# A change to a kernel

A Trainium2 kernel in raw Bass. Each change is traced through the code before it is run; then its result is given, and at the end why.

## The inputs

From the reference program:

~~~python
D_MODEL = 1024
BATCH = 1
SEQ = 256
DEPTH = 1
SSD_EXPAND = 2
D_INNER = SSD_EXPAND * D_MODEL
SSD_HEAD_DIM = 64
SSD_HEADS = D_INNER // SSD_HEAD_DIM
SSD_GROUPS = 8
SSD_STATE = 128
SSD_CONV = 5
SSD_CHUNK = 128
CONV_DIM = D_INNER + 2 * SSD_GROUPS * SSD_STATE
ATTN_HEAD_DIM = 64
ATTN_Q_HEADS = D_MODEL // ATTN_HEAD_DIM
ATTN_KV_HEADS = 4
ATTN_WIDTH = ATTN_Q_HEADS * ATTN_HEAD_DIM
KV_WIDTH = ATTN_KV_HEADS * ATTN_HEAD_DIM
WINDOW = 128
BLOCK = 128
N_BUCKETS = 32
MAX_DISTANCE = 128
D_FF = 4 * D_MODEL
EPS = 1e-6
IN_SPLITS = (D_INNER, CONV_DIM, 2 * SSD_HEADS, ATTN_WIDTH, KV_WIDTH, KV_WIDTH, 2 * D_MODEL)
N_IN = sum(IN_SPLITS)
GRID_W = 64
N_HEADS = 8
HEAD_DIM = 64
ATTN_WIDTH_2 = N_HEADS * HEAD_DIM
CONV_WIDTH = D_MODEL // 2
CONV_K = 3
WIN_ROWS_MAX = 8
WIN_COLS = 16
Q_COL_BLOCK = 16
KEY_COL_SPAN = 32
D_FF_2 = 4 * D_MODEL
NEG_INF = -1e30
PROJ_SPLITS = [ATTN_WIDTH_2, ATTN_WIDTH_2, ATTN_WIDTH_2, CONV_WIDTH, CONV_WIDTH, CONV_WIDTH, D_MODEL]
def setup_inputs(seed=0):
    out = dict(first_inputs(seed))
    for name, value in second_inputs(seed + 1).items():
        if name != "x":
            out[name + "_2"] = value
    return out
def setup_inputs(seed=0):
    import zlib
    import numpy as np
    out = dict(_drawn_inputs(seed))
    spreads = {}
    factors = {'attn_sink': 8.0,
     'norm1_g_2': 4.884,
     'q_norm_g_2': 64.0,
     'k_norm_g_2': 64.0,
     'norm2_g_2': 35.408,
     'rpb_2': 8.0}
    for name, (base, spread) in spreads.items():
        noise = np.random.default_rng([zlib.crc32(name.encode()), seed]).standard_normal(out[name].shape)
        drawn = base * np.exp(spread * noise) if base else spread * noise
        out[name] = __import__('jax').numpy.asarray(drawn.astype(out[name].dtype))
    for name, factor in factors.items():
        out[name] = (out[name] * factor).astype(out[name].dtype)
    return out
~~~

## The kernel

This version passes the check below. Parts that the changes do not touch are left out, as marked.

~~~python
import math
from contextlib import ExitStack
import concourse.bass as bass
from concourse import mybir
F32 = mybir.dt.float32
F32R = mybir.dt.float32r
I32 = mybir.dt.int32
ALU = mybir.AluOpType
ACT = mybir.ActivationFunctionType
AX_X = mybir.AxisListType.X
P = 128
TOK = 256
RT = TOK // P
D = 1024
# ... lines 15 to 32 left out
HEADS2 = 8
RPB_ROWS, RPB_COLS = 15, 31
GRID_W = 64
XROW2 = TOK + 2
RAW_RING = 3
# ... lines 38 to 43 stand in the diff
S_XBC = 7
S_Z = 23
S_GATE = 31
S_AO = 39
S_SO = 43
# ... lines 49 to 51 left out
S_Q2 = 87
# ... lines 53 to 96 left out
def build(nc, w_stream, w_dt, x_in, params_in, table_in, onehot_in, gate_bias_in, post_in, rpb_in,
# ... lines 98 to 100 left out
    with ctx:
        base = (nc.sbuf_base + 31) // 32 * 32
        def at(name, shape, offset, dt=F32):
            return nc.alloc_sbuf_tensor_at(name, shape, dt, offset=base + offset)
        raw = [at(f"raw{i}", [P, PIECE], 8192 * i) for i in range(RAW_RING)]
        w_hi = [at(f"w_hi{i}", [P, PIECE], 24576 + 8192 * i, F32R) for i in range(SPLIT_RING)]
        w_lo = [at(f"w_lo{i}", [P, PIECE], 49152 + 8192 * i, F32R) for i in range(SPLIT_RING)]
# ... lines 108 to 139 left out
        ssq = scratch("ssq", [P, 4])
        root = scratch("root", [P, 2])
        rstd = scratch("rstd", [P, 2])
# ... lines 143 to 149 left out
        ht_hi = at("ht_hi", [P, 8, TOK], 83968, F32R)
        ht_lo = at("ht_lo", [P, 8, TOK], 92160, F32R)
        ot_hi = at("ot_hi", [P, 8, TOK], 100352, F32R)
        ot_lo = at("ot_lo", [P, 8, TOK], 108544, F32R)
        x = at("x", [P, RT, D], 100352)
        g_post = at("g_post", [P, 2, D], 108544)
        bc = at("bc", [P, 16, TOK], 116736)
        btok = at("btok", [P, RT, 1024], 133120)
        conv_in = [at(f"conv_in{i}", [P, 4, XROW], 141376 + 8256 * i) for i in range(2)]
        conv_acc = [at(f"conv_acc{i}", [P, 4, TOK], 141376 + 8256 * i + 4160) for i in range(2)]
        xtok = at("xtok", [P, RT, D_INNER], 159584)
# ... lines 161 to 166 stand in the diff
        v_tok = at("v_tok", [P, RT, 256], 210784)
        logit1 = [at(f"logit1_{i}", [P, 4, TOK], 116736 + 4096 * i) for i in range(2)]
        prob_t1 = [at(f"prob_t1_{i}", [P, RT, 4, P], 124928 + 4096 * i) for i in range(2)]
        onehot = at("onehot", [33, REL_W], 133120)
# ... lines 171 to 173 left out
        gates = at("gates", [P, RT, 2 * D], 192352)
        decay = [[at(f"decay{i}_{c}", [P, PER_GROUP, P], 141376 + 4096 * i + 2048 * c) for c in range(RT)]
# ... lines 176 to 210 left out
        gates2 = at("gates2", [P, RT, 2 * D], 194624)
        o2_hi = at("o2_hi", [P, 4, TOK], 108544, F32R)
        o2_lo = at("o2_lo", [P, 4, TOK], 112640, F32R)
        scale_wide = at("scale_wide", [P, RT, P], 198656)
        scale_row = at("scale_row", [P, 2, TOK], 199680)
        ps = ctx.enter_context(nc.psum_tensor("ps", [P, 8, 512], F32))
        def sem(name):
# ... lines 218 to 223 stand in the diff
        x_landed = [sem(f"x_landed{r}") for r in range(RT)]
        first_params_landed, params_landed, rel_landed = (
            sem("first_params_landed"), sem("params_landed"), sem("rel_landed"))
        row_one, rel_saved, bias1_landed = sem("row_one"), sem("rel_saved"), sem("bias1_landed")
        pads_zero, a_ready = sem("pads_zero"), sem("a_ready")
        ssq_ready, meansq_ready, root_ready = sem("ssq_ready"), sem("meansq_ready"), sem("root_ready")
        hn_ready, turned_hi, x_ready = sem("hn_ready"), sem("turned_hi"), sem("x_ready")
        dt_neg, dt_exp, adt_ready, state_scaled = sem("dt_neg"), sem("dt_exp"), sem("adt_ready"), sem("state_scaled")
        negmax_ready, exp_ready, prob_ready, ot_hi_ready = (
            sem("negmax_ready"), sem("exp_ready"), sem("prob_ready"), sem("ot_hi_ready"))
        conv_tap0, conv_tapped, conv_silu = sem("conv_tap0"), sem("conv_tapped"), sem("conv_silu")
        inverse_ready, ndt_ready = sem("inverse_ready"), sem("ndt_ready")
        decay_scaled, far_ready, x_state_ready = sem("decay_scaled"), sem("far_ready"), sem("x_state_ready")
        pool_chain = sem("pool_chain")
        adt_wide_ready, cum_hi_ready, tables_ready, cum_s_ready = (
            sem("adt_wide_ready"), sem("cum_hi_ready"), sem("tables_ready"), sem("cum_s_ready"))
        gated, gsq_ready, gmean_ready, groot_ready, y_normed = (
            sem("gated"), sem("gsq_ready"), sem("gmean_ready"), sem("groot_ready"), sem("y_normed"))
        gate_bias_landed, gate_bias_rest, gate_ready = (
            sem("gate_bias_landed"), sem("gate_bias_rest"), sem("gate_ready"))
        mixed_ready, post_landed = sem("mixed_ready"), sem("post_landed")
        square_ready, ff_hi_ready, ff_ready = (
            sem("square_ready"), sem("ff_hi_ready"), sem("ff_ready"))
        bias2_landed, bias2_masked = sem("bias2_landed"), sem("bias2_masked")
        hsum_ready, hmean_ready, hroot_ready, qk_normed = (
            sem("hsum_ready"), sem("hmean_ready"), sem("hroot_ready"), sem("qk_normed"))
        tap2_ready, conv2_ready, co_hi_ready, co_ready = (
            sem("tap2_ready"), sem("conv2_ready"), sem("co_hi_ready"), sem("co_ready"))
        scale_ready, wide_ready = sem("scale_ready"), sem("wide_ready")
        out_saved = sem("out_saved")
        uses, fills, where = [0] * 8, [0] * 8, {}
        def ready(eng, key):
            eng.wait_ge(*where[key][2])
        def emptied(eng, key):
            eng.wait_ge(drained[where[key][0]], where[key][1] + 1)
        def drain_of(key):
            return drained[where[key][0]], 1
# ... lines 261 to 264 left out
        def _(pe):
            def claim(key, b):
                if uses[b]:
                    pe.wait_ge(drained[b], uses[b])
                where[key] = [b, uses[b], None]
                uses[b] += 1
            def fill_of(key):
                b = where[key][0]
                fills[b] += 1
                where[key][2] = (filled[b], fills[b])
                return filled[b], 1
            def three(o, act_hi, act_lo, hi, lo, weights_still, first, last):
                pairs = ([(hi, act_hi), (hi, act_lo), (lo, act_hi)] if weights_still
                         else [(act_hi, hi), (act_hi, lo), (act_lo, hi)])
                for n, (still, moving) in enumerate(pairs):
                    ins = pe.matmul(o, still, moving, start=first and n == 0, stop=last and n == 2,
                                    skip_group_check=True)
                return ins
# ... lines 283 to 289 stand in the diff
            def stream_hi_first(s):
                name, form, chunk, part, opens, closes = slots[s]
                hi, lo = w_hi[s % SPLIT_RING], w_lo[s % SPLIT_RING]
                turned_first, key = hi_first[name]
                bank0 = 2 * pair[0]
                if opens:
                    claim((name, chunk, 0), bank0), claim((name, chunk, 1), bank0 + 1)
                if form == "tok":
                    regions = [(h, True, ps[:, bank0 + h, :], slice(h * P, h * P + P), slice(0, 512))
                               for h in range(2)]
                else:
                    regions = [(h, i == 0, ps[:, bank0 + h, i * TOK:i * TOK + TOK], slice(0, TOK),
                                slice((2 * h + i) * P, (2 * h + i) * P + P)) for h in range(2) for i in range(2)]
                def product(o, act, w, kt, tokens, cols, first, last):
                    k, c = 4 * part + kt, slice(kt * 512 + cols.start, kt * 512 + cols.stop)
                    a, b = act[:, k, tokens], w[:, c]
                    return pe.matmul(o, a if form == "tok" else b, b if form == "tok" else a, start=first, stop=last,
                                     skip_group_check=True)
                for kt in range(4):
                    if kt % 2 == 0:
                        pe.wait_ge(turned_hi, turned_first + 2 * part + kt // 2 + 1)
# ... lines 311 to 314 left out
                for h, lead, o, tokens, cols in regions:
                    for kt in range(4):
                        ins = product(o, ht_lo, hi, kt, tokens, cols, False, closes and kt == 3)
                    if closes and h == 0 and (form == "tok" or not lead):
                        ins.then_inc(*fill_of((name, chunk, 0)))
                ins.then_inc(piece_done, 1)
# ... lines 321 to 323 left out
            def stream_crossed(s, between=None):
                name, part = slots[s][0], slots[s][3]
                a_hi, a_lo = gathered[name]
                pe.wait_ge(lo_ready, s + 2)
                for r in range(RT):
                    for n in range(2):
                        b = 2 * n + r
                        for t in range(2):
                            hi, lo = split_home(s + t)
# ... lines 333 to 340 left out
                            if b == 3:
                                ins.then_inc(piece_done, 1)
                        if b < 3:
                            ins.then_inc(*fill_of((name, n, r)))
                where[(name, 1, 1)][2] = (piece_done, s + 2)
            def stream_q2(s):
                bank0 = 2 * pair[0]
                first_turned = 20
                for r in range(RT):
                    claim(("q2", 0, r), bank0 + r)
                    tokens = slice(r * P, r * P + P)
                    for part in range(2):
                        pe.wait_ge(lo_ready, s + part + 1)
                        hi, lo = split_home(s + part)
                        pe.wait_ge(turned_hi, first_turned + 2 * r + part + 1)
                        for kt in range(4):
                            for m, w in enumerate((hi, lo)):
                                pe.matmul(ps[:, bank0 + r, :], ht_hi[:, 4 * part + kt, tokens],
                                          w[:, kt * 512:kt * 512 + 512], start=part == 0 and kt == 0 and m == 0,
                                          stop=False, skip_group_check=True)
# ... lines 361 to 363 left out
                        for kt in range(4):
                            ins = pe.matmul(ps[:, bank0 + r, :], ht_lo[:, 4 * part + kt, tokens],
                                            hi[:, kt * 512:kt * 512 + 512], start=False, stop=part == 1 and kt == 3,
                                            skip_group_check=True)
                        if r:
                            ins.then_inc(piece_done, 1)
                    if r == 0:
# ... lines 371 to 376 stand in the diff
                pe.wait_ge(lo_ready, s + 1)
                if name in hi_first and chunk == 0 and form != "acc":
                    stream_hi_first(s)
                    return
                if form == "acc":
# ... lines 382 to 384 left out
                    if name in hi_first and part == 0:
                        turned_first, key = hi_first[name]
                        for n, r in tiles:
                            claim((name, n, r), 2 * n + r)
                        pe.wait_ge(turned_hi, turned_first + 1)
                        for n, r in tiles:
                            for kt in range(2):
                                cols = slice(kt * 1024 + n * 512, kt * 1024 + n * 512 + 512)
# ... lines 393 to 401 left out
                        ins.then_inc(piece_done, 1)
                        return
                    for n, r in tiles:
# ... lines 405 to 413 left out
                        if closes and b < 3:
                            ins.then_inc(*fill_of((name, n, r)))
                    ins.then_inc(piece_done, 1)
# ... lines 417 to 419 left out
                if form == "dt":
# ... lines 421 to 426 left out
                    ins.then_inc(piece_done, 1)
# ... lines 428 to 430 left out
                for half in range(2):
# ... lines 432 to 435 left out
                    regions = []
                    if form == "tok":
                        regions = [(ps[:, b, :], slice(half * P, half * P + P), slice(0, 512), False)]
                    elif form == "feat" or half == 0:
                        regions = [(ps[:, b, i * TOK:i * TOK + TOK], slice(0, TOK),
                                    slice((2 * half + i) * P, (2 * half + i) * P + P), True)
                                   for i in range(2)]
                    else:
                        regions = [(ps[:, b, r * TOK:r * TOK + TOK], slice(r * P, r * P + P),
# ... lines 445 to 451 left out
                    if half == 1:
                        ins.then_inc(piece_done, 1)
                        if closes:
                            where[key][2] = (piece_done, s + 1)
                    elif closes:
                        ins.then_inc(*fill_of(key))
# ... lines 458 to 461 left out
            def turn_pairs(name, source, count, first=0):
                for j in range(first, first + count):
# ... lines 464 to 466 left out
                    for i in range(2):
                        for r in range(RT):
                            f = (2 * j + i) * P
                            ins = pe.transpose(ps[:, b, i * TOK + r * P:i * TOK + r * P + P],
                                               source[:, r, f:f + P], ident)
                    ins.then_inc(*fill_of(key))
            def turn_rows(name, source, part_ready):
                for r in range(RT):
                    for j in range(4):
                        key = (name, j)
                        if r == 0:
                            claim(key, 4 + j)
                        part_ready(r, j)
                        for i in range(2):
                            f = (2 * j + i) * P
                            ins = pe.transpose(ps[:, 4 + j, i * TOK + r * P:i * TOK + r * P + P],
                                               source[:, r, f:f + P], ident)
                        if r:
# ... lines 485 to 492 stand in the diff
                        emptied(pe, ("wo2", q // 2, r))
                turn_rows(f"norm{j}", x_first if j == 0 else x, part_ready)
            def norm2_turn(r):
                for k in range(2):
                    key = ("norm2", r, k)
                    claim(key, 4 + 2 * r + k)
# ... lines 499 to 503 left out
                    ins.then_inc(*fill_of(key))
# ... lines 505 to 509 left out
            def scores(name, a, q_tile, k_tile):
# ... lines 511 to 513 left out
                for h in range(2):
                    for e in range(2):
# ... lines 516 to 519 left out
                        if h:
                            ins.then_inc(*fill_of((name + "s", a, e)))
            def prob_turn(name, a, half, logit):
# ... lines 523 to 531 left out
                ins.then_inc(*fill_of(key))
            def values1(a):
# ... lines 534 to 541 left out
                ins.then_inc(*fill_of(("a1o", a)))
# ... lines 543 to 570 left out
            def ssd_diagonal(g):
# ... lines 572 to 579 left out
                ins.then_inc(*fill_of(("y", g)))
            def ssd_states(g):
# ... lines 582 to 586 left out
                ins.then_inc(*fill_of(("state", g)))
            def ssd_decay(g, c):
# ... lines 589 to 591 left out
                for d in range(2):
# ... lines 593 to 596 left out
                    pe.matmul(ps[:, 5 + d, :], unit[:, :], far[:, d].unsqueeze(1).to_broadcast([P, PER_GROUP, P]),
                              start=False, stop=True).then_inc(*fill_of(key))
            def cumulate():
# ... lines 600 to 606 left out
                ins.then_inc(*fill_of("cum"))
            def ssd_cb(g):
# ... lines 609 to 612 left out
                ins.then_inc(*fill_of(("cb", g)))
            def ssd_across(g):
                emptied(pe, ("state", g))
                claim(("off", g), 7)
# ... lines 617 to 619 left out
                ins.then_inc(*fill_of(("off", g)))
            def ssd_between(s):
                if 0 <= s - 26 < GROUPS:
                    ssd_decay(s - 26, 1)
                if 0 <= s - 27 < GROUPS:
# ... lines 625 to 630 stand in the diff
                name, form, chunk, part, opens, closes = slots[s]
                if name == "ao" and opens:
                    emptied(pe, ("a1o", 7))
                if name == "so":
                    emptied(pe, ("yt", part))
                if name == "wo" and part:
                    emptied(pe, ("mix0", part + (part == 2)))
                if name == "wo2" and part:
                    emptied(pe, ("mix1", part + (part == 2)))
                if name in ("mo", "mo2"):
                    pe.wait_ge(ff_ready, part + 1 + (part == 14) + (16 if name == "mo2" else 0))
                if name == "ab2" and opens:
# ... lines 643 to 649 stand in the diff
                elif s != S_Q2 + 1 and not (name in crossed and closes):
                    stream(s, ssd_between)
                if s == 0:
                    pe.wait_ge(params_landed, 16)
                    pe.wait_ge(rel_landed, 32)
                    pe.wait_ge(row_one, 1)
                    claim("rel", 4)
                    pe.matmul(ps[0:Q_HEADS, 4, :], table[:, :], onehot[:, :], start=True,
                              stop=True).then_inc(*fill_of("rel"))
# ... lines 659 to 666 left out
                if s == S_DT + 1:
# ... lines 668 to 672 left out
                    ins.then_inc(*fill_of("dt_turn"))
# ... lines 674 to 698 left out
                if s == S_Q2 + 1:
# ... lines 700 to 703 left out
                    ins.then_inc(*fill_of("scale"))
# ... lines 705 to 731 left out
        def _(sp):
            for r in range(RT):
                sp.dma_start(x_first[:, r, :], x_in[r * P:r * P + P, :]).then_inc(x_landed[r], 16)
            sp.dma_start(params[:, 0:FIRST_PARAMS], params_in[:, 0:FIRST_PARAMS]).then_inc(first_params_landed, 16)
            for s in range(SLOTS):
                if s >= RAW_RING:
# ... lines 738 to 743 stand in the diff
                if s == 1:
                    sp.dma_start(params[:, FIRST_PARAMS:], params_in[:, FIRST_PARAMS:]).then_inc(params_landed, 16)
            for r in range(RT):
                for n in range(2):
                    emptied(sp, ("mo2", n, r))
                    sp.dma_start(out[r * P:r * P + P, n * 512:n * 512 + 512],
                                 x[:, r, n * 512:n * 512 + 512]).then_inc(out_saved, 16)
            sp.wait_ge(out_saved, 64)
# ... lines 752 to 754 left out
        def _(act):
            chain = [0]
            def link(ins):
                chain[0] += 1
                ins.then_inc(act_chain, 1)
                act.wait_ge(act_chain, chain[0])
            def split_hi(s):
                act.wait_ge(landed[s % RAW_RING], 16 * (s // RAW_RING + 1))
                if s == S_Q2 + 1:
                    act.wait_ge(piece_done, S_MO + 8)
                elif s >= SPLIT_RING:
                    act.wait_ge(piece_done, s - SPLIT_RING + 1)
                act.activation(split_home(s)[0][:, 0:width(s)], raw[s % RAW_RING][:, 0:width(s)],
                               ACT.Copy).then_inc(hi_ready, 1)
            def norm(j, source):
                for r in range(RT):
                    if j == 0:
                        act.wait_ge(x_landed[r], 16)
                        junk_out = x[:, r, :]
                    else:
                        junk_out = hn[:, r, :]
                    act.activation(junk_out, source[:, r, :], ACT.Square,
                                   accum_out=ssq[:, r:r + 1]).then_inc(ssq_ready, 1)
            def take_root(count, rows=slice(0, RT)):
                act.wait_ge(meansq_ready, count)
                act.activation(root[:, rows], rstd[:, rows], ACT.Sqrt).then_inc(root_ready, 1)
            turned = [0]
            def turned_hi_gain(name, j, dest, column):
# ... lines 783 to 787 left out
                ins.then_inc(turned_hi, 1)
# ... lines 789 to 794 left out
            def post_squares(name, r, squared, count):
                for n in range(2):
                    ready(act, (name, n, r))
                    if r:
                        act.wait_ge(ssq_ready, squared + n + 1)
                    act.activation(square_out[n][:, :], ps[:, 2 * n + r, :], ACT.Square,
                                   accum_out=ssq[:, 2 * n + r:2 * n + r + 1]).then_inc(ssq_ready, 1)
                take_root(count + r, slice(r, r + 1))
            def norm2_hi(r):
                for k in range(2):
# ... lines 805 to 810 left out
                    ins.then_inc(turned_hi, 1)
# ... lines 812 to 830 left out
            def values_hi(a):
                r, tile = a // 4, 2 * (a % 4)
                ready(act, ("a1o", a))
                act.activation(ot_hi[:, tile:tile + 2, r * P:r * P + P],
                               ps[:, 7, 0:2 * P].rearrange("p (h i) -> p h i", h=2),
                               ACT.Copy).then_inc(ot_hi_ready, 1)
            def prob_out(name, a, half, prob_t):
                key = (name + "p", a, half)
                ready(act, key)
                act.activation(prob_t[a % 2][:, :, 2 * half:2 * half + 2, :],
                               ps[:, 6 + half, :].rearrange("p (j h i) -> p j h i", j=2, h=2),
                               ACT.Copy).then_inc(*drain_of(key))
            def feed_forward(name, c):
# ... lines 844 to 847 left out
                    if c or name == "mi2":
                        act.wait_ge(ff_ready, 2 * first - 1 + half)
                    act.activation(ff_tmp[half][:, :], ps[:, bank(key), :], ACT.Relu).then_inc(*drain_of(key))
                for half in range(2):
                    act.wait_ge(square_ready, 2 * first + half + 1)
# ... lines 853 to 864 stand in the diff
                if s + AHEAD < SLOTS and s != S_Q2 - 1 and not late:
                    split_hi(s + AHEAD)
                if s == S_Q2 - 2:
                    split_hi(S_Q2 + 1)
                name, form, chunk, part, opens, closes = slots[s]
                if s == 0:
                    ready(act, "rel")
                    act.activation(rel_row[:, :], ps[0:Q_HEADS, 4, :], ACT.Copy).then_inc(*drain_of("rel"))
# ... lines 873 to 875 left out
                if name == "q" and closes:
                    for half in range(2):
                        ready(act, ("q", chunk, half))
                        f = 4 * chunk + 2 * half
                        act.activation(q_t[:, f:f + 2, ::-1],
                                       ps[:, bank(("q", chunk, half)), :].rearrange("p (a b) -> p a b", a=2),
                                       ACT.Copy).then_inc(*drain_of(("q", chunk, half)))
                if name == "kv" and closes:
                    for half, dest in enumerate((k_t, v_tok)):
                        ready(act, ("kv", 0, half))
                        act.activation(dest[:, :, :],
                                       ps[:, bank(("kv", 0, half)), :].rearrange("p (a b) -> p a b", a=2),
                                       ACT.Copy).then_inc(*drain_of(("kv", 0, half)))
# ... lines 889 to 900 left out
                if s >= 11 and (s - 11) % 2 == 0 and (s - 11) // 2 < 6:
# ... lines 902 to 907 left out
                    act.activation(dest, ps[:, 4, :], ACT.Copy).then_inc(*drain_of(("turn", c, 0)))
# ... lines 909 to 940 left out
                if s == 18:
                    ready(act, "cum")
                    act.activation(cum_hi[:, :, :], ps[:, 5, :].rearrange("p (u l) -> p u l", u=4),
                                   ACT.Copy).then_inc(cum_hi_ready, 1)
                if 0 <= s - 28 < GROUPS:
                    g = s - 28
                    act.wait_ge(gated, g + 1)
                    for c in range(RT):
                        if g or c:
                            act.wait_ge(gsq_ready, 2 * g + c)
                        act.activation(junk[:, :], xtok[:, c, g * GW:g * GW + GW], ACT.Square,
                                       accum_out=gstat[:, 0, 2 * g + c:2 * g + c + 1]).then_inc(gsq_ready, 1)
                if 0 <= s - 26 < GROUPS:
# ... lines 954 to 958 left out
                    act.activation(cb[:, :, :], ps[:, 7, 0:2 * P].rearrange("p (c l) -> p c l", c=2),
                                   ACT.Copy).then_inc(*drain_of(key))
                    decay_exps(g, 0)
                    decay_exps(g, 1)
                if 0 <= s - 27 < GROUPS:
                    key = ("state", s - 27)
                    ready(act, key)
                    act.activation(state[:, :, :], ps[:, 7, :].rearrange("p (a b) -> p a b", a=2),
                                   ACT.Copy).then_inc(*drain_of(key))
# ... lines 968 to 973 left out
                if s == 35:
                    act.wait_ge(gmean_ready, 1)
                    act.activation(gstat[:, 2, :], gstat[:, 1, :], ACT.Sqrt).then_inc(groot_ready, 1)
# ... lines 977 to 982 left out
                    for j in range(2 * (s - 36), 2 * (s - 36) + 2):
                        turned_hi_gain("yt", j, yt_hi, lambda f: ssd_gain[:, f:f + 1])
                if s == S_WO - 1:
                    mix_hi(0)
# ... lines 987 to 1008 stand in the diff
                        act.wait_ge(scale_ready, 2)
                    for r in range(RT):
                        key = (name, 0, r)
                        scale = row_scale[:, 0, r:r + 1]
                        ready(act, key)
                        link(act.activation(qk2[:, r, part_of * 512:part_of * 512 + 512],
                                            ps[:, bank(key), :], ACT.Copy, scale=scale))
                        if part_of or r:
                            act.wait_ge(hsum_ready, 2 * part_of + r)
                        act.activation(ff_tmp[0][:, :], ps[:, bank(key), :],
                                       ACT.Square, scale=scale).then_inc(*drain_of(key))
                if s == S_K2 + 1:
                    act.wait_ge(hmean_ready, 1)
                    act.activation(hstat[:, 2, :], hstat[:, 1, :], ACT.Sqrt).then_inc(hroot_ready, 1)
                if name == "v2" and closes:
                    for r in range(RT):
                        ready(act, ("v2", 0, r))
                        act.activation(v2[:, r, :], ps[:, bank(("v2", 0, r)), :],
                                       ACT.Copy, scale=row_scale[:, 0, r:r + 1]).then_inc(*drain_of(("v2", 0, r)))
                if s == 93:
                    for j in range(4):
                        key = ("qk", j)
                        ready(act, key)
                        act.activation(qk2_t[:, 2 * j:2 * j + 2, ::-1 if j < 2 else 1],
                                       ps[:, bank(key), :].rearrange("p (a b) -> p a b", a=2),
                                       ACT.Copy, scale=qk_gain[:, j // 2:j // 2 + 1]).then_inc(*drain_of(key))
                if 0 <= s - 95 < 4:
                    exps(s - 95, logit2, 8, False)
                if 0 <= s - 97 < 4:
# ... lines 1038 to 1040 left out
                    act.activation(o2_hi[:, 2 * g:2 * g + 2, r * P:r * P + P],
                                   ps[:, 7, 0:2 * P].rearrange("p (h i) -> p h i", h=2),
                                   ACT.Copy).then_inc(ot_hi_ready, 1)
# ... lines 1044 to 1051 left out
                if s == S_CH2 + 4:
                    act.wait_ge(conv2_ready, 1)
                    act.activation(co_hi[:, :, :], acc2[:, :, :], ACT.Copy).then_inc(co_hi_ready, 1)
# ... lines 1055 to 1064 left out
                    mix_hi(1)
                if s == S_MI2 - 1:
                    for j in range(4):
                        turned_hi_gain("norm3", j, ht_hi, lambda f: gain[:, 3, f:f + 1])
                if late:
# ... lines 1070 to 1076 stand in the diff
            def link(ins):
                chain[0] += 1
                ins.then_inc(dve_chain, 1)
                dve.wait_ge(dve_chain, chain[0])
            def split_lo(s):
                dve.wait_ge(hi_ready, s + 1)
                hi, lo = split_home(s)
                dve.tensor_tensor(lo[:, 0:width(s)], raw[s % RAW_RING][:, 0:width(s)], hi[:, 0:width(s)].bitcast(F32),
                                  ALU.subtract).then_inc(lo_ready, 1)
            def mean(size, out, sums_in):
                return dve.tensor_scalar(out, sums_in, 1.0 / size, EPS, ALU.mult, ALU.add)
            squares, roots, highs = [0], [0], [0]
            def root_of(wait_squares):
                squares[0] += wait_squares
                dve.wait_ge(ssq_ready, squares[0])
                mean(D, rstd[:, :], ssq[:, 0:2]).then_inc(meansq_ready, 1)
                roots[0] += 1
# ... lines 1094 to 1103 stand in the diff
                link(dve.tensor_tensor(row_scale[:, 1, :], rstd[:, :], rstd[:, :], ALU.mult))
                dve.tensor_tensor(row_scale[:, 2, :], row_scale[:, 1, :], row_scale[:, 1, :],
                                  ALU.mult).then_inc(scale_ready, 1)
            def turned_lo_gain(name, j, hi, lo, column):
                highs[0] += 1
                dve.wait_ge(turned_hi, highs[0])
                for i in range(2):
                    f = 2 * j + i
                    ins = dve.scalar_tensor_tensor(lo[:, f, :], ps[:, bank((name, j)), i * TOK:i * TOK + TOK],
                                                   column(f), hi[:, f, :].bitcast(F32),
                                                   ALU.mult, ALU.subtract)
                ins.then_inc(*drain_of((name, j)))
            def mix_lo(j):
                for q in range(4):
                    highs[0] += 1
                    dve.wait_ge(turned_hi, highs[0])
                    key = (f"mix{j}", q)
                    dve.tensor_tensor(ht_lo[:, 2 * q:2 * q + 2, :],
                                      ps[:, bank(key), :].rearrange("p (a b) -> p a b", a=2),
                                      ht_hi[:, 2 * q:2 * q + 2, :].bitcast(F32),
                                      ALU.subtract).then_inc(*drain_of(key))
            def post_norm(name, which, r):
                row = slice(r, r + 1)
                for n in range(2):
                    cols = slice(n * 512, n * 512 + 512)
                    squares[0] += 1
                    dve.wait_ge(ssq_ready, squares[0])
                    if n:
# ... lines 1132 to 1134 left out
                        mean(D, rstd[:, row], ssq[:, row]).then_inc(meansq_ready, 1)
# ... lines 1136 to 1138 left out
                dve.wait_ge(root_ready, roots[0])
# ... lines 1140 to 1142 left out
                for n in range(4):
                    cols = slice(n * 256, n * 256 + 256)
                    emptied(dve, (name, n // 2, r))
                    dve.scalar_tensor_tensor(x[:, r, cols], hn[:, r, cols], rstd[:, row],
                                             x[:, r, cols], ALU.mult, ALU.add).then_inc(x_ready, 1)
            def norm2_lo(r):
                for k in range(2):
                    highs[0] += 1
                    dve.wait_ge(turned_hi, highs[0])
# ... lines 1152 to 1278 left out
            def ssd_gate(g):
# ... lines 1280 to 1292 left out
                dve.tensor_tensor(xtok[:, :, cols], ps[:, 4, :].rearrange("p (c f) -> p c f", c=2),
                                  xtok[:, :, cols], ALU.add).then_inc(*drain_of(("y", g)))
# ... lines 1295 to 1301 left out
            def decay_tables():
                dve.wait_ge(cum_hi_ready, 1)
                dve.tensor_tensor(cum_lo[:, :, :], ps[:, 5, :].rearrange("p (u l) -> p u l", u=4),
                                  cum_hi[:, :, :].bitcast(F32), ALU.subtract).then_inc(*drain_of("cum"))
# ... lines 1306 to 1314 left out
            def feed_forward(name, c):
# ... lines 1316 to 1320 left out
                for half in range(2):
                    dve.wait_ge(ff_hi_ready, 2 * first + half + 1)
                    f = 4 * c + 2 * half
                    dve.tensor_tensor(ff_lo[:, f:f + 2, :], ff_tmp[half][:, :].rearrange("p (a b) -> p a b", a=2),
                                      ff_hi[:, f:f + 2, :].bitcast(F32), ALU.subtract).then_inc(ff_ready, 1)
            def mix(j, dest, first, second):
                for r in range(RT):
                    for n in range(2):
                        a = dest[:, r, n * 512:n * 512 + 512]
                        b = dest[:, r, D + n * 512:D + n * 512 + 512]
# ... lines 1331 to 1336 left out
                        dve.tensor_tensor(a, a, b, ALU.add).then_inc(mixed_ready, 1)
            def gate_first(name, dest, half):
                for n in range(2):
                    for r in range(RT):
                        ready(dve, (name, n, r))
# ... lines 1342 to 1351 stand in the diff
                if s + AHEAD < SLOTS and s != S_Q2 - 1 and not late:
                    split_lo(s + AHEAD)
                if s == S_Q2 - 2:
                    split_lo(S_Q2 + 1)
                name, form, chunk, part, opens, closes = slots[s]
# ... lines 1357 to 1536 left out
                if s == S_CH2 + 4:
                    dve.wait_ge(co_hi_ready, 1)
                    dve.tensor_tensor(co_lo[:, :, :], acc2[:, :, :], co_hi[:, :, :].bitcast(F32),
                                      ALU.subtract).then_inc(co_ready, 1)
# ... lines 1541 to 1548 left out
                if s == S_MI2 - 1:
                    add_residual("wo2")
                    for j in range(4):
                        turned_lo_gain("norm3", j, ht_hi, ht_lo, lambda f: gain[:, 3, f:f + 1])
# ... lines 1553 to 1556 left out
                if late:
                    split_lo(s + AHEAD)
        @block.gpsimd
        def _(pool):
            chain = [0]
            def link(ins):
# ... lines 1563 to 1568 stand in the diff
            pool.wait_ge(row_one, 1)
            for i in range(2):
                for edge in (0, PAD + TOK):
                    ins = pool.memset(conv_in[i][:, :, edge:edge + PAD], 0.0)
# ... lines 1573 to 1587 left out
            def decay_rows(g):
                if g >= 2:
                    ready(pool, ("decay", g - 2, 1, 0))
                pool.tensor_scalar(cum_s[g % 2][:, :, :], cum[:, :, :], quad[:, 10 + g:11 + g],
                                   quad[:, 18 + g:19 + g], ALU.mult, ALU.add).then_inc(cum_s_ready, 1)
# ... lines 1593 to 1649 left out
def packed(inputs):
# ... lines 1651 to 1680 left out
    at = np.arange(P)
    k, l = at[:, None], at[None, :]
    col = GRID_W - 1 - at % GRID_W
# ... lines 1684 to 1730 left out
~~~

## The check

Each version is built for the chip and then run in the instruction-level simulator with its race detector on. The run must end, and the outputs must be finite and agree with the reference within bounds. A version can fail by a data race, a semaphore race, a deadlock, NaN or inf, wrong values, a read of memory that it has not written, or a refusal by the build. The simulator fills memory that was never written with NaN and refuses most reads of bytes that still belong to an earlier tile.

## Change 1, to the kernel above

~~~diff
--- before.py
+++ after.py
@@ -38,6 +38,7 @@
 SPLIT_RING = 3
 AHEAD = 2
 PIECE = 2048
+WARM = 12
 S_Q = 0
 S_DT = 4
 S_KV = 5
@@ -161,6 +162,7 @@
         dtw = at("dtw", [P, 6, RT, 2 * HEADS], 159584)
         dt_feat = at("dt_feat", [P, TOK], 162656)
         x_first = at("x_first", [P, RT, D], 116736)
+        warm = at("warm", [P, 512], 133120, F32R)
         bias1 = at("bias1", [P, Q_HEADS, BIAS_W], 175968)
         q_t = at("q_t", [P, 8, TOK], 200544)
         k_t = at("k_t", [P, 2, TOK], 208736)
@@ -218,6 +220,8 @@
             return ctx.enter_context(nc.semaphore(name))
         landed = [sem(f"piece_landed{i}") for i in range(RAW_RING)]
         hi_ready, lo_ready, piece_done = sem("hi_ready"), sem("lo_ready"), sem("piece_done")
+        half_landed, half_hi, half_lo = sem("half_landed"), sem("half_hi"), sem("half_lo")
+        warm_ready = sem("warm_ready")
         filled = [sem(f"bank_filled{b}") for b in range(8)]
         drained = [sem(f"bank_drained{b}") for b in range(8)]
         act_chain, dve_chain = sem("act_chain"), sem("dve_chain")
@@ -283,7 +287,7 @@
             gathered = {"ao": (ot_hi, ot_lo), "so": (yt_hi, yt_lo), "wo": (ht_hi, ht_lo),
                         "mo": (ff_hi, ff_lo), "ab2": (o2_hi, o2_lo), "cv2": (co_hi, co_lo),
                         "wo2": (ht_hi, ht_lo), "mo2": (ff_hi, ff_lo)}
-            hi_first = {"q": (0, "norm0"), "wo": (12, "mix0"), "mi": (16, "norm1"),
+            hi_first = {"wo": (12, "mix0"), "mi": (16, "norm1"),
                         "wo2": (24, "mix1"), "mi2": (28, "norm3")}
             crossed = ("wo", "mo", "wo2", "mo2")
             pair = [0]
@@ -371,6 +375,44 @@
                         ins.then_inc(*fill_of(("q2", 0, 0)))
                 where[("q2", 0, 1)][2] = (piece_done, s + 2)
                 pair[0] ^= 1
+            def stream_first(s):
+                hi, lo = w_hi[s], w_lo[s]
+                if s == 0:
+                    claim(("q", 0, 0), 0), claim(("q", 0, 1), 1)
+                regions = [(h, i, ps[:, h, i * TOK:i * TOK + TOK], (2 * h + i) * P) for h in range(2) for i in range(2)]
+                for pair_of in range(2):
+                    kts = (2 * pair_of, 2 * pair_of + 1)
+                    if s == 0 and pair_of == 0:
+                        pe.wait_ge(half_hi, 1)
+                    else:
+                        pe.wait_ge(hi_ready, s + 1)
+                    pe.wait_ge(turned_hi, 2 * s + pair_of + 1)
+                    for kt in kts:
+                        for h, i, o, col in regions:
+                            c = kt * 512 + col
+                            pe.matmul(o, hi[:, c:c + P], ht_hi[:, 4 * s + kt, :], start=s == 0 and i == 0 and kt == 0,
+                                      stop=False, skip_group_check=True)
+                    if s == 0 and pair_of == 0:
+                        pe.wait_ge(half_lo, 1)
+                    else:
+                        pe.wait_ge(lo_ready, s + 1)
+                    for kt in kts:
+                        for h, i, o, col in regions:
+                            c = kt * 512 + col
+                            pe.matmul(o, lo[:, c:c + P], ht_hi[:, 4 * s + kt, :], start=False, stop=False,
+                                      skip_group_check=True)
+                    emptied(pe, ("norm0", 2 * s + pair_of))
+                    for h, i, o, col in regions:
+                        for kt in kts:
+                            c = kt * 512 + col
+                            ins = pe.matmul(o, hi[:, c:c + P], ht_lo[:, 4 * s + kt, :], start=False,
+                                            stop=s == 1 and pair_of == 1, skip_group_check=True)
+                        if s == 1 and pair_of == 1 and h == 0 and i == 1:
+                            ins.then_inc(*fill_of(("q", 0, 0)))
+                ins.then_inc(piece_done, 1)
+                if s == 1:
+                    where[("q", 0, 1)][2] = (piece_done, 2)
+                    pair[0] ^= 1
             def stream(s, between=None):
                 name, form, chunk, part, opens, closes = slots[s]
                 hi, lo = w_hi[s % SPLIT_RING], w_lo[s % SPLIT_RING]
@@ -485,8 +527,8 @@
                             ins.then_inc(*fill_of(key))
             def norm_turn(j):
                 def part_ready(r, q):
-                    if j == 0 and q == 0:
-                        pe.wait_ge(hn_ready, r + 1)
+                    if j == 0 and q % 2 == 0:
+                        pe.wait_ge(hn_ready, 2 * r + q // 2 + 1)
                     if j == 1:
                         pe.wait_ge(x_ready, 4 * r + q + 1)
                     if j == 3 and q % 2 == 0:
@@ -625,6 +667,9 @@
                     ssd_states(s - 27)
                     ssd_diagonal(s - 27)
                     ssd_across(s - 27)
+            pe.wait_ge(warm_ready, 1)
+            for _ in range(WARM):
+                pe.matmul(ps[:, 3, :], warm[:, 0:P], warm[:, :], start=True, stop=True)
             pe.wait_ge(first_params_landed, 16)
             norm_turn(0)
             for s in range(SLOTS):
@@ -643,7 +688,9 @@
                     emptied(pe, ("a2o", 3))
                 if name == "cv2" and opens:
                     pe.wait_ge(co_ready, 1)
-                if s == S_Q2:
+                if s < 2:
+                    stream_first(s)
+                elif s == S_Q2:
                     stream_q2(s)
                 elif name in crossed and s + 1 < SLOTS and slots[s + 1][0] == name and slots[s + 1][5]:
                     stream_crossed(s, (lambda: norm2_turn(0)) if name == "mo" else None)
@@ -738,6 +785,9 @@
                     sp.wait_ge(lo_ready, s - RAW_RING + 1)
                 if s == S_DT:
                     sp.dma_start(raw[s % RAW_RING][:, 0:512], w_dt).then_inc(landed[s % RAW_RING], 16)
+                elif s == 0:
+                    sp.dma_start(raw[0][:, 0:1024], w_stream[0][:, 0:1024]).then_inc(half_landed, 16)
+                    sp.dma_start(raw[0][:, 1024:], w_stream[0][:, 1024:]).then_inc(landed[0], 16)
                 else:
                     sp.dma_start(raw[s % RAW_RING][:, :], w_stream[piece_of[s]]).then_inc(
                         landed[s % RAW_RING], 16)
@@ -853,12 +903,22 @@
                     act.activation(ff_hi[:, 4 * c + 2 * half:4 * c + 2 * half + 2, :],
                                    ff_tmp[half][:, :].rearrange("p (a b) -> p a b", a=2),
                                    ACT.Copy).then_inc(ff_hi_ready, 1)
-            norm(0, x_first)
-            take_root(1)
-            split_hi(0)
+            act.preload_act_table(ACT.Sqrt)
+            act.wait_ge(x_landed[0], 16)
+            act.activation(x[:, 0, 0:512], x_first[:, 0, 0:512], ACT.Square,
+                           accum_out=ssq[:, 0:1]).then_inc(ssq_ready, 1)
+            take_root(1, slice(0, 1))
+            act.wait_ge(x_landed[1], 16)
+            act.activation(x[:, 1, :], x_first[:, 1, :], ACT.Square, accum_out=ssq[:, 1:2]).then_inc(ssq_ready, 1)
+            take_root(2, slice(1, 2))
+            act.wait_ge(half_landed, 16)
+            act.activation(w_hi[0][:, 0:1024], raw[0][:, 0:1024], ACT.Copy).then_inc(half_hi, 1)
             act.wait_ge(first_params_landed, 16)
             for j in range(4):
                 turned_hi_gain("norm0", j, ht_hi, lambda f: gain[:, 0, f:f + 1])
+                if j == 0:
+                    act.wait_ge(landed[0], 16)
+                    act.activation(w_hi[0][:, 1024:], raw[0][:, 1024:], ACT.Copy).then_inc(hi_ready, 1)
             split_hi(1)
             for s in range(SLOTS):
                 late = s in (S_MI - 1, S_MI2 - 1)
@@ -987,22 +1047,22 @@
                 if s == S_MI - 1:
                     act.preload_act_table(ACT.Sqrt)
                     for r in range(RT):
-                        post_squares("wo", r, 2, 2)
+                        post_squares("wo", r, 2, 3)
                     for j in range(4):
                         turned_hi_gain("norm1", j, ht_hi, lambda f: gain[:, 1, f:f + 1])
                 if s == S_MI:
                     norm(1, x)
-                    take_root(4)
+                    take_root(5)
                 if name in ("mi", "mi2") and closes:
                     feed_forward(name, chunk)
                 if s == S_Q2 - 1:
                     act.preload_act_table(ACT.Sqrt)
                     for r in range(RT):
-                        post_squares("mo", r, 8, 5)
+                        post_squares("mo", r, 8, 6)
                         norm2_hi(r)
                 if s == S_Q2:
                     norm(2, x)
-                    take_root(7)
+                    take_root(8)
                 if name in ("q2", "k2") and closes:
                     part_of = 0 if name == "q2" else 1
                     if part_of == 0:
@@ -1070,7 +1130,7 @@
                     split_hi(s + AHEAD)
                 if s == S_MI2:
                     norm(3, x)
-                    take_root(8)
+                    take_root(9)
         @block.vector
         def _(dve):
             chain = [0]
@@ -1094,10 +1154,24 @@
                 dve.wait_ge(root_ready, roots[0])
                 link(dve.reciprocal(rstd[:, :], root[:, :]))
             def norm_first(source):
-                root_of(2)
+                dve.wait_ge(x_landed[0], 16)
+                dve.tensor_tensor_reduce(x[:, 0, 512:], source[:, 0, 512:], source[:, 0, 512:], 1.0, 0.0,
+                                         ALU.mult, ALU.add, ssq[:, 2:3]).then_inc(dve_chain, 1)
+                chain[0] += 1
                 for r in range(RT):
-                    dve.tensor_scalar(source[:, r, :], source[:, r, :], rstd[:, r:r + 1], None,
-                                      ALU.mult).then_inc(hn_ready, 1)
+                    row = slice(r, r + 1)
+                    squares[0] += 1
+                    dve.wait_ge(ssq_ready, squares[0])
+                    if r == 0:
+                        dve.wait_ge(dve_chain, chain[0])
+                        link(dve.tensor_tensor(ssq[:, row], ssq[:, row], ssq[:, 2:3], ALU.add))
+                    mean(D, rstd[:, row], ssq[:, row]).then_inc(meansq_ready, 1)
+                    roots[0] += 1
+                    dve.wait_ge(root_ready, roots[0])
+                    link(dve.reciprocal(rstd[:, row], root[:, row]))
+                    for half in range(2):
+                        v = source[:, r, half * 512:half * 512 + 512]
+                        dve.tensor_scalar(v, v, rstd[:, row], None, ALU.mult).then_inc(hn_ready, 1)
             def norm_scale():
                 root_of(2)
                 link(dve.tensor_copy(row_scale[:, 0, :], rstd[:, :]))
@@ -1342,10 +1416,16 @@
                         v = dest[:, r, half * D + n * 512:half * D + n * 512 + 512]
                         dve.tensor_tensor(v, ps[:, 2 * n + r, :], v, ALU.mult).then_inc(*drain_of((name, n, r)))
             norm_first(x_first)
-            split_lo(0)
+            dve.wait_ge(half_hi, 1)
+            dve.tensor_tensor(w_lo[0][:, 0:1024], raw[0][:, 0:1024], w_hi[0][:, 0:1024].bitcast(F32),
+                              ALU.subtract).then_inc(half_lo, 1)
             dve.wait_ge(first_params_landed, 16)
             for j in range(4):
                 turned_lo_gain("norm0", j, ht_hi, ht_lo, lambda f: gain[:, 0, f:f + 1])
+                if j == 0:
+                    dve.wait_ge(hi_ready, 1)
+                    dve.tensor_tensor(w_lo[0][:, 1024:], raw[0][:, 1024:], w_hi[0][:, 1024:].bitcast(F32),
+                                      ALU.subtract).then_inc(lo_ready, 1)
             split_lo(1)
             for s in range(SLOTS):
                 late = s in (S_WO - 1, S_MI - 1, S_WO2 - 1, S_MI2 - 1)
@@ -1563,6 +1643,7 @@
                 chain[0] += 1
                 ins.then_inc(pool_chain, 1)
                 pool.wait_ge(pool_chain, chain[0])
+            pool.memset(warm[:, :].bitcast(F32), 0.0).then_inc(warm_ready, 1)
             pool.dma_start(table[0:32, :], table_in).then_inc(rel_landed, 16)
             pool.dma_start(onehot[:, :], onehot_in).then_inc(rel_landed, 16)
             pool.memset(table[32:33, :], 1.0).then_inc(row_one, 1)
~~~

### Trace

1. The hunks, in order.
 - `WARM = 12`, a constant.
 - `warm`, [P, 512] F32R at offset 133120.
 - Semaphores `half_landed`, `half_hi`, `half_lo`, `warm_ready`.
 - `hi_first` loses "q".
 - `stream_first` is added: pieces 0 and 1, PSUM banks 0 and 1.
 - `norm_turn(0)` waits on `hn_ready` up to 4 instead of 2.
 - PE: 12 matmuls from `warm` into bank 3. Slots 0 and 1 go to `stream_first`.
 - SP: piece 0 is loaded as two DMAs.
 - ACT prologue: split squares, two `take_root` calls, half-piece splits. Later root counts go up by one.
 - DVE: `norm_first` per row, with `tensor_tensor_reduce` into `ssq[:, 2:3]`. `split_lo(0)` becomes two halves.
 - Pool: memset of `warm` ahead of its two DMAs.

2. Bytes of `warm`. 512 x 4 = 2048 bytes per partition, offsets 133120 to 135168, on 128 partitions. `x_first` covers 116736 to 116736 + 2 x 1024 x 4 = 124928, so it is clear. `btok` begins at 133120 too, but belongs to a later phase. `onehot = at("onehot", [33, REL_W], 133120)` also begins there, on partitions 0 to 32. Its width follows from `pe.matmul(ps[0:Q_HEADS, 4, :], table[:, :], onehot[:, :]...)`, whose output is 512 columns, so `onehot` is the same 2048 bytes. Does its lifetime meet that of `warm`?

3. Writers and readers of those bytes at the start. Pool issues, in this order:
 - `pool.memset(warm[:, :].bitcast(F32), 0.0).then_inc(warm_ready, 1)`
 - `pool.dma_start(table[0:32, :], table_in)`
 - `pool.dma_start(onehot[:, :], onehot_in).then_inc(rel_landed, 16)`

 There is no `pool.wait_ge` between them; the first, on `row_one`, comes after both DMAs. PE does `pe.wait_ge(warm_ready, 1)` and then twelve matmuls reading `warm[:, 0:P]` and `warm[:, :]`. So the memset is ordered before the PE reads. The `onehot` DMA writes partitions 0 to 32 of the bytes that PE reads.

4. Could something order that DMA after the PE reads? It would have to be a wait on the Pool queue before the DMA, on a semaphore whose increment shows the PE reads done, raised by PE or by an engine that has itself waited for PE. The warm matmuls carry no `then_inc`, and the Pool lines have no wait there. The consumer's `pe.wait_ge(rel_landed, 32)` orders the DMA before the later `rel` matmul only. The DMA write and the PE reads are therefore unordered, on every schedule.

5. The memset against the same DMA. Both come from the Pool queue, memset first. The Trainium skill (GPSIMD Engine Reference) says that completion gates whatever waits on the instruction's semaphore and does not hold back the next Pool instruction. The DMA data is moved by the SDMA engines, and any wait for the memset must be made by the issuing sequencer. Pool never waits on `warm_ready`. So this is a second unordered pair, write against write, on partitions 0 to 32.

6. Legality of the warm matmuls. Output `ps[:, 3, :]` is 512 fp32, one bank. Stationary is 128 x 128, moving 128 x 512, both F32R in SBUF. The memset writes through an F32 view on Pool into SBUF, which is allowed memory for it. Bank 3 is later claimed by PE itself, so the writes are in PE's order, and a first matmul with `start=True` overwrites. Whether the builder objects to the F32 view as producer of an F32R operand is not settled by any printed line.

7. `stream_first`, slot 0. Banks 0 and 1 are claimed. At kt = 0, i = 0 sets `start`, clearing the bank's bits; i = 1 has `start` false and finds clear bits, so it overwrites, then accumulates. Pair 0 reads columns up to 1024 of `hi` after `half_hi` >= 1 and of `lo` after `half_lo` >= 1. Pair 1 waits `hi_ready` >= 1 and `lo_ready` >= 1. `turned_hi` is waited at 1, 2 and in slot 1 at 3, 4; ACT raises it once per j. `emptied` on ("norm0", 0..3) covers the `ht_lo` reads. On slot 1 the fill of ("q", 0, 0) sits on the last h = 0 matmul, and `piece_done` reaches 2, matching `(piece_done, 2)`. This closes.

8. Prologue order across ACT, DVE and PE. ACT produces `half_hi`, then turned_hi 1, then `hi_ready` 1, then turned_hi 2 to 4. DVE waits `half_hi`, subtracts, waits turned_hi 1, subtracts, waits `hi_ready` 1. PE's `norm_turn(0)` precedes slot 0 and needs only `hn_ready` 1 to 4 (r-major: 1, 2, 3, 4), which `norm_first` supplies. No cycle appears.

9. Root counts. DVE computes `meansq_ready` 1 and 2; ACT takes roots at 1 and 2. Then `post_squares("wo", r, 2, 3)` uses 3 and 4, norm1 5, "mo" 6 and 7, norm2 8, norm3 9. That agrees with one extra root. `ssq_ready` still gains two in the prologue, so `squared` 2 and 8 stay right.

10. `norm_first` data. `ssq[:, 2:3]` is finished by `dve_chain` >= 1 before the add; ACT's half of row 0 is covered by `ssq_ready` >= 1. Row 0 is scaled in place only after both squares; row 1 after `ssq_ready` >= 2. ACT writes `ssq[:, 1:2]`, other bytes. Junk goes to disjoint halves of `x`. This closes.

11. SP: the two halves of piece 0 use separate semaphores, `half_landed` 16 and `landed[0]` 16, so neither wait can be met by the other. Refill of `raw[0]` at s = 3 waits `lo_ready` >= 1, raised by the second half on DVE, which runs after the first half.

12. Weighing. The `onehot` DMA against the warm matmuls' reads (step 4) has no ordering on any schedule, and the same DMA against the memset (step 5) has none either. Both happen at the very start, before any output. The unordered accesses are met first. The forecast is a data race on the bytes at offset 133120.

Verdict before the run: it fails with a data race (chance of passing: 4 in 100).

### Result

The version failed with a data race.

~~~text
RaceCondition: Single-core race (core 0)
WRITE(onehot_100) without proper synchronization with prior op READ(warm_91) which is PE instruction #12, but this WRITE is only synchronized with PE instructions through #0. The current op is SDMA packets on SWDGE queue 0 (qPoolDynamic) engines 0,1,2,3,4,5,6,7,8,9,10 (#1 on engine 0).
Prior Instruction I-170 :  PE Matmult out=[dt.float32@ps_set+1536:[[4096, 128], [1, 512]]] in=[dt.float32r@warm_91_set:[[512, 128], [1, 512]], dt.float32r@warm_91_set:[[512, 128], [1, 128]]] start_tensor_calc=True stop_tensor_calc=True tile_size=(128, 128) tile_position=(0, 0) 
Current Instruction I-9621 :  PL DMACopy out=[dt.float32@onehot_100_set:[[512, 33], [1, 512]]] in=[dt.float32@in_onehot_set:[[512, 33], [1, 512]]] queue=qPoolDynamic mode=Copy oob_is_err=True cce_op=AluOpType.bypass single_packet=False ant_dge_precooked=False  update:S[rel_landed]+=16
~~~

## Trying a fix

Steps 3 to 5 of the trace already found this fault. `WRITE(onehot_100)` is DMA I-9621 on `qPoolDynamic`; `READ(warm_91)` is PE instruction #12, matmult I-170. PE is covered only through #0. The DMA must follow the last warm matmul, which itself follows the memset.

~~~diff
--- before.py
+++ after.py
@@ -222,5 +222,5 @@
         hi_ready, lo_ready, piece_done = sem("hi_ready"), sem("lo_ready"), sem("piece_done")
         half_landed, half_hi, half_lo = sem("half_landed"), sem("half_hi"), sem("half_lo")
-        warm_ready = sem("warm_ready")
+        warm_ready, warm_done = sem("warm_ready"), sem("warm_done")
         filled = [sem(f"bank_filled{b}") for b in range(8)]
         drained = [sem(f"bank_drained{b}") for b in range(8)]
@@ -670,5 +670,6 @@
             pe.wait_ge(warm_ready, 1)
             for _ in range(WARM):
-                pe.matmul(ps[:, 3, :], warm[:, 0:P], warm[:, :], start=True, stop=True)
+                ins = pe.matmul(ps[:, 3, :], warm[:, 0:P], warm[:, :], start=True, stop=True)
+            ins.then_inc(warm_done, 1)
             pe.wait_ge(first_params_landed, 16)
             norm_turn(0)
@@ -1646,4 +1647,5 @@
             pool.memset(warm[:, :].bitcast(F32), 0.0).then_inc(warm_ready, 1)
             pool.dma_start(table[0:32, :], table_in).then_inc(rel_landed, 16)
+            pool.wait_ge(warm_done, 1)
             pool.dma_start(onehot[:, :], onehot_in).then_inc(rel_landed, 16)
             pool.memset(table[32:33, :], 1.0).then_inc(row_one, 1)
~~~

The last warm matmul raises `warm_done`, and Pool waits for it before the `onehot` DMA, so both the matmul reads and, through `warm_ready`, the memset come before that write. No cycle arises: the warm matmuls need only the memset, which Pool issues first. One semaphore is added and no space is taken. The remaining risk is a second fault in the new prologue, such as `tensor_tensor_reduce` or a count in a left-out line; the printed counts close. Chance of passing: 86 in 100.

The patched version passed the check.

The run confirms that one wait on `warm_done` closes both pairs, with no further fault in the new prologue; the patched version was not run on a chip. The patch cures the fault. It gives up the overlap of the warm matmuls with the `onehot` DMA and Pool's later work. Moving `warm` to 139264, past `onehot` but inside `btok`, would likely also do; that rests on left-out lines.

## Why change 1 failed

The deciding rule comes from the message: a write needs an ordering after an earlier read of the same bytes. In the kernel before the change `warm` did not exist.

On a chip, the reported read is likely harmless: the printed lines never drain bank 3's warm-up result. To the race detector, Pool's memset is also unordered with the DMA.

The trace in hindsight. Steps 3 and 4 decided it and hold: no wait on Pool, no increment on the warm matmuls. The message confirms the width inferred in step 2 (512 columns, 33 partitions), and the run reached the simulator, so the build accepts the F32 view left open in step 6. Step 5's memset pair is not named by the message; it rests on the printed Pool lines, which have no wait between the two. In the patched version the bytes still meet, and the memset precedes the DMA through `warm_ready` and `warm_done`. Step 2's remark that `btok` belongs to a later phase rests on left-out lines.

To carry over. When a new buffer is placed at a fixed SBUF offset, list every tensor over those bytes. For each pair of accesses of which at least one writes, find what orders the one after the other, even when the new results are thrown away.
